# A change to a kernel

A Trainium2 kernel in Tile. Each change is traced through the code before it is run; then its result is given, and at the end why.

## The inputs

From the reference program:

~~~python
D_MODEL = 1024
BATCH = 1
SEQ = 512
DEPTH = 1
CHUNK = 64
N_MEM = 256
EPS = 1e-6
NEG_INF = -1e30
N_NORMS = 6
BRANCH_DIM = D_MODEL // 2
N_BRANCH = 3
HEAD_DIM = 64
A_Q_HEADS = BRANCH_DIM // HEAD_DIM
A_KV_HEADS = 2
A_GROUP = A_Q_HEADS // A_KV_HEADS
A_Q_DIM = A_Q_HEADS * HEAD_DIM
A_KV_DIM = A_KV_HEADS * HEAD_DIM
WINDOW = 128
WINDOW_CHUNKS = WINDOW // CHUNK
ATT_BLOCK = 128
SGU_CHUNK = 128
SGU_GROUPS = 4
SGU_DIM = BRANCH_DIM
SGU_GROUP_DIM = SGU_DIM // SGU_GROUPS
POOL_WINDOWS = (2, 4, 8, 16)
POOL_GROUPS = 4
POOL_DIM = BRANCH_DIM
POOL_GROUP_DIM = POOL_DIM // POOL_GROUPS
IN_SIZES = (A_Q_DIM, A_KV_DIM, A_KV_DIM, SGU_DIM, SGU_DIM, POOL_DIM, N_BRANCH * D_MODEL)
IN_DIM = A_Q_DIM + 2 * A_KV_DIM + 2 * SGU_DIM + POOL_DIM + N_BRANCH * D_MODEL
MEM_HEADS = 4
MEM_HEAD_DIM = 128
MEM_DIM = MEM_HEADS * MEM_HEAD_DIM
D_FF = 4 * D_MODEL
kernel_name = "hybrid_gated_parallel_streaming_trunk"
_drawn_inputs = setup_inputs
def setup_inputs(seed: int = 0) -> dict:
    key = jax.random.key(seed)
    ks = jax.random.split(key, 20)
    f32 = jnp.float32
    def dense(k, shape, fan_in):
        return jax.random.normal(k, shape, f32) * (fan_in ** -0.5)
    return {
        "x": jax.random.normal(ks[0], (BATCH, SEQ, D_MODEL), f32),
        "mem": jax.random.normal(ks[1], (BATCH, N_MEM, D_MODEL), f32),
        "g_norm": 1.0 + 0.1 * jax.random.normal(ks[2], (DEPTH, N_NORMS, D_MODEL), f32),
        "g_mem": 1.0 + 0.1 * jax.random.normal(ks[3], (DEPTH, D_MODEL), f32),
        "w_in": dense(ks[4], (DEPTH, D_MODEL, IN_DIM), D_MODEL),
        "attn_sinks": 0.5 * jax.random.normal(ks[5], (DEPTH, A_Q_HEADS), f32),
        "w_spatial": dense(ks[6], (DEPTH, SGU_GROUPS, SGU_CHUNK, SGU_CHUNK), SGU_CHUNK),
        "b_spatial": 1.0 + 0.1 * jax.random.normal(ks[7], (DEPTH, SGU_GROUPS, SGU_CHUNK), f32),
        "g_sgu": 1.0 + 0.1 * jax.random.normal(ks[8], (DEPTH, SGU_DIM), f32),
        "w_pool": dense(ks[9], (DEPTH, POOL_GROUPS, POOL_GROUP_DIM, POOL_GROUP_DIM), POOL_GROUP_DIM),
        "pool_scale": 1.0 + 0.1 * jax.random.normal(ks[10], (DEPTH, POOL_DIM), f32),
        "w_branch": dense(ks[11], (DEPTH, N_BRANCH, BRANCH_DIM, D_MODEL), BRANCH_DIM),
        "w_out": dense(ks[12], (DEPTH, D_MODEL, D_MODEL), D_MODEL),
        "w_q_mem": dense(ks[13], (DEPTH, D_MODEL, MEM_DIM), D_MODEL),
        "w_kv_mem": dense(ks[14], (DEPTH, D_MODEL, 2 * MEM_DIM), D_MODEL),
        "w_o_mem": dense(ks[15], (DEPTH, MEM_DIM, D_MODEL), MEM_DIM),
        "w_up": dense(ks[16], (DEPTH, D_MODEL, D_FF), D_MODEL),
        "w_down": dense(ks[17], (DEPTH, D_FF, D_MODEL), D_FF),
    }
def setup_inputs(seed=0):
    import zlib
    import numpy as np
    out = dict(_drawn_inputs(seed))
    spreads = {}
    factors = {'attn_sinks': 23.983}
    for name, (base, spread) in spreads.items():
        noise = np.random.default_rng([zlib.crc32(name.encode()), seed]).standard_normal(out[name].shape)
        drawn = base * np.exp(spread * noise) if base else spread * noise
        out[name] = __import__('jax').numpy.asarray(drawn.astype(out[name].dtype))
    for name, factor in factors.items():
        out[name] = (out[name] * factor).astype(out[name].dtype)
    return out
~~~

## The kernel

This version passes the check below. Parts that the changes do not touch are left out, as marked.

~~~python
import math
from contextlib import ExitStack
import numpy as np
import concourse.bass as bass
import concourse.tile as tile
from concourse import mybir
from concourse._compat import with_exitstack
F32 = mybir.dt.float32
F32R = mybir.dt.float32r
AF = mybir.ActivationFunctionType
ALU = mybir.AluOpType
AX = mybir.AxisListType
P = 128
D = 1024
S = 512
NT = S // P
KD = D // P
HALF = 256
M = 256
EPS = 1e-6
NEG = -8e30
NSLOT, NHALF, NBIG = 29, 9, 8
# ... lines 23 to 27 left out
UPK, UP0 = 4, 6
NPAIR = 4
# ... lines 30 to 35 left out
T_GATE = T_PC + 4
T_BR = T_GATE + 24
T_OUT = T_BR + 12
T_QM = T_OUT + 8
T_KM = T_QM + 4
T_VM = T_KM + 4
T_OM = T_VM + 4
T_UP = T_OM + 4
T_DN = T_UP + 32
START = (T_K, T_V, T_Q)
N_W = T_DN + 32
C_ID, C_MA, C_M0, C_RC = 0, 128, 384, 640
C_N = 656
# ... lines 49 to 55 stand in the diff
    sl = ctx.enter_context(tc.tile_pool(name="sl", bufs=1))
    pp = ctx.enter_context(tc.tile_pool(name="pp", bufs=8, space=bass.MemoryType.PSUM))
    cs = per.tile([P, C_N], F32, name="cs")
    vc = per.tile([P, V_N], F32, name="vc")
    ident = cs[:, C_ID:C_ID + P]
    ones = per.tile([P, 1], F32, name="ones")
    mhalf = per.tile([P, 4], F32, name="mhalf")
    nc.vector.memset(ones, 1.0)
    nc.vector.memset(mhalf, -0.5)
    def slot(name, dt=F32, shape=None):
        return sl.tile(shape or [P, S], dt, name=name, tag="slot", bufs=NSLOT)
    late = []
    def half(name):
        return late[0].tile([P, HALF], F32, name=name, tag="half", bufs=NHALF)
    def tiny(name):
        return sl.tile([P, 4], F32, name=name, tag=name, bufs=3)
    def pair(name, shape=None):
        return slot(name + "h", F32R, shape), slot(name + "l", F32R, shape)
    def pair_of(pool, name):
        return tuple(pool.tile([P, S], F32R, name=name + z, tag="act", bufs=2 * KD) for z in "hl")
    def bank(name="ps"):
        return pp.tile([P, 512], F32, name=name, tag="ps")
    keep = tc.keep_in_program_order
    def mm(*args, **kw):
        keep(nc.tensor.matmul(*args, **kw))
    def turn(o, i):
        keep(nc.tensor.transpose(o, i, ident))
    wdma = {}
    nparts = [0]
    def parts_of(name, shape=None):
        nparts[0] += 1
        pool, n = (late[0], NMORE) if late and nparts[0] % 4 == 0 else (wp, NRING)
        return tuple(pool.tile(shape or [P, 1024], F32R, name=f"w{c}{name}", tag=f"w{c}", bufs=n) for c in ("hi", "lo"))
    def wraw(i):
        return wp.tile([P, 1024], F32, name=f"wraw{i}", tag="wraw", bufs=2)
    def wtiles(i):
        return wraw(i), *parts_of(i)
    def wtile(i, fence=()):
        raw, hi, lo = wtiles(i)
        wdma[i] = nc.sync.dma_start(raw, wst[i]).ins
        with ExitStack() as c:
            for ins in fence:
                c.enter_context(tc.issue_after(ins))
            split(hi, lo, raw)
        return hi, lo
    def after(i, dst, src):
        with tc.issue_after(wdma[i]):
            nc.sync.dma_start(dst, src)
    def free(ins):
        return ins
    def split(hi, lo, src, order=free):
        return (order(nc.scalar.copy(hi, src)).ins,
                order(nc.vector.tensor_tensor(lo, src, hi.bitcast(F32), op=ALU.subtract)).ins)
    def split_scaled(hi, lo, src, g, order=free):
        order(nc.scalar.activation(hi, src, AF.Identity, scale=g))
        order(nc.vector.scalar_tensor_tensor(lo, src, g, hi.bitcast(F32), op0=ALU.mult, op1=ALU.subtract))
    def mm3(o, a, b, first, last):
        mm(o, lhsT=a[0], rhs=b[0], start=first, stop=False)
        mm(o, lhsT=a[0], rhs=b[1], start=False, stop=False)
        mm(o, lhsT=a[1], rhs=b[0], start=False, stop=last)
    def blk(w, j, n=P):
        return tuple(z[:, j * n:(j + 1) * n] for z in w)
    def cut(act, lo, hi):
        return tuple(z[:, lo:hi] for z in act)
    def halfcut(hf):
        return hf * HALF, (hf + 1) * HALF
    def gemm(w, act, j0, nk, ps, lo=0, hi=S):
        for k in range(nk):
            mm3(ps, blk(w, j0 + k), cut(act[k], lo, hi), k == 0, k == nk - 1)
    def sqacc(sacc, src, first, n, eng=None, order=free):
        if first:
            order(nc.scalar.activation(sacc, src, AF.Square))
        else:
            sq = half("sq") if n == HALF else slot("sq")
            order(nc.scalar.activation(sq, src, AF.Square))
            order((eng or nc.vector).tensor_tensor(sacc, sacc, sq, op=ALU.add))
    class Rstd:
        def __init__(self, sacc, n, dim=D):
            self.t = n // P
            ps = bank()
            for i in range(self.t):
                mm(ps[:, i:i + 1], lhsT=sacc[:, i * P:(i + 1) * P], rhs=ones, start=True, stop=True)
            ms, self.rs = tiny("ms"), sl.tile([P, 4], F32, name="rs", tag="rs", bufs=4)
            nc.vector.tensor_scalar(ms[:, :self.t], ps[:, :self.t], 1.0 / dim, EPS, op0=ALU.mult, op1=ALU.add)
            nc.gpsimd.tensor_tensor(self.rs[:, :self.t], ms[:, :self.t], mhalf[:, :self.t], op=ALU.pow)
        def spread(self):
            ps = bank()
            for i in range(self.t):
                mm(ps[:, i * P:(i + 1) * P], lhsT=self.rs[:, i:i + 1].broadcast_to([P, P]), rhs=ident,
                   start=True, stop=True)
            return ps[:, :self.t * P]
        def copied(self):
            n = self.t * P
            t = half("rb") if n == HALF else slot("rb")
            self.end = nc.vector.tensor_copy(t, self.spread()).ins
            return t
    with ExitStack() as c1:
        a = c1.enter_context(tc.tile_pool(name="a", bufs=1))
        def whole(name, dt=F32, shape=None):
            return a.tile(shape or [P, 4, HALF], dt, name=name, tag="s", bufs=8)
        rows2 = [a.tile([P, 2, S], F32, name=f"xr{i}", tag="wq", bufs=4) for i in range(4)]
        prob = {0: whole("s0")}
        warm, ps = slot("warm"), bank()
        nc.vector.memset(warm, 0.0)
        nc.scalar.activation(warm[:, P:2 * P], warm[:, :P], AF.Identity)
        for _ in range(WARM):
            mm(ps[:, :P], lhsT=warm[:, :P], rhs=warm[:, :P], start=True, stop=True)
        x0 = [slot(f"x0_{k}") for k in range(KD)]
        xg = [pair(f"xg{k}") for k in range(KD)]
# ... lines 165 to 190 left out
        def block(i, w=None, fence=()):
            ps = bank()
            gemm(w or wtile(i, fence), xg, 0, KD, ps)
            return ps
# ... lines 195 to 227 left out
        def products(n):
            ks = max(n - 1, 0) * P
# ... lines 230 to 238 left out
        def scores(i):
# ... lines 240 to 244 left out
            mx, ng, es, den, rd = (tiny(z) for z in ("mx", "ng", "es", "den", "rd"))
# ... lines 246 to 257 left out
        def normalised(i):
            es, den, rd = stats[i]
# ... lines 260 to 264 left out
        def turned(i):
            n, h = units[i]
            ptr[i] = tuple(whole(f"t{i}{z}", F32R, [P, 2, S]) for z in "hl")
            for kb in range(2 if n else 1):
                pt = bank()
# ... lines 270 to 272 left out
        def mixed(i):
            n, h = units[i]
            r = slice(h * 64, (h + 1) * 64)
            ks = max(n - 1, 0)
            po = bank()
# ... lines 278 to 319 left out
        for i in range(len(units) + LAG):
# ... lines 321 to 332 left out
            if i == 0:
                pt = bank()
# ... lines 335 to 358 left out
        nc.gpsimd.tensor_tensor(rsv, msv, mhalf, op=ALU.pow)
        def sub(o, p, q):
            nc.vector.tensor_tensor(o, p, q, op=ALU.subtract)
        def add(o, p, q):
            nc.vector.tensor_tensor(o, p, q, op=ALU.add)
        def mul(o, p, q):
            nc.vector.tensor_tensor(o, p, q, op=ALU.mult)
# ... lines 366 to 370 left out
        xs = {i: tuple(whole(f"x{i}{z}", F32R) for z in "hl") for i in (5, 7, 6, 3)}
        def quarters(j):
            lo, hi = rows2[j], rows2[2 + j]
# ... lines 374 to 398 left out
        wq, sg, acc, pss = {}, {}, {}, {}
        def quarter(n, ab, of="wq"):
# ... lines 401 to 411 left out
        def gready(n, i):
            if i == 1:
                src = wq[0]
            if i == 5:
                for pp in range(2):
                    add(wq[0][pp], wq[0][pp], wq[1][pp])
                src = wq[0]
            if i == 2:
                src = wq[2] = quarter(n, 2, "raw")
            if i == 6:
                src = wq[0]
            if i == 7:
                src = wq[1]
            if i == 4:
                for pp in range(2):
                    add(wq[0][pp], wq[0][pp], wq[2][pp])
                src = wq[0]
            if i == 3:
                src = quarter(n, 3, "raw")
            ws = []
# ... lines 432 to 473 left out
        def bunit(n, cc, t, ws):
# ... lines 475 to 477 left out
            if n == 0:
                acc[t, cc] = slot(f"acc{t}{cc}")
                nc.scalar.copy(acc[t, cc], ps)
            else:
                z = sg[t, cc]
                mul(z, z, ps)
                add(acc[t, cc], acc[t, cc], z)
        def bready(n, cc):
            return [wtile(T_BR + 4 * n + 2 * cc + p) for p in range(2)]
        def spatial():
            yb = quad("ybh"), quad("ybl")
            ys[1] = each(yb)
            for g in range(4):
                ps = bank()
                for n in range(NT):
                    mm(ps[:, n * P:(n + 1) * P], lhsT=vn[n][:, g * P:(g + 1) * P], rhs=wsT[:, g, :], start=True, stop=True)
                t = slot(f"sp{g}")
                nc.vector.tensor_tensor(t.rearrange("p (n i) -> p n i", n=NT), ps.rearrange("p (n i) -> p n i", n=NT),
                                        bsp[:, g:g + 1, :].broadcast_to([P, NT, P]), op=ALU.add)
                mul(t, t, u[:, g, :])
                split(*ys[1][g], t)
        def pooled():
            ps = [bank() for _ in range(4)]
            for g in range(4):
                mm(ps[g], lhsT=wpool[:, g, :], rhs=c[:, g, :], start=True, stop=True)
            yc = quad("ych"), quad("ycl")
            ys[2] = each(yc)
            for g in range(4):
                split_scaled(*ys[2][g], ps[g], vc[:, V_PS + g:V_PS + g + 1])
        mg = []
        def merged(hf):
            if not mg:
                mg.extend(pair(f"mg{k}") for k in range(KD))
            for k in range(0, KD, 2):
                pt = bank()
                for kk2 in range(2):
                    for tb in range(2):
                        turn(pt[:, kk2 * HALF + tb * P:kk2 * HALF + (tb + 1) * P],
                             acc[2 * hf + tb, k // 4][:, (k % 4 + kk2) * P:(k % 4 + kk2 + 1) * P])
                for kk2 in range(2):
                    split(*cut(mg[k + kk2], *halfcut(hf)), pt[:, kk2 * HALF:(kk2 + 1) * HALF])
        G = [1, 5, 2, 6, 7, 4, 3]
        steps = [("B", 0, 0), ("B", 0, 1), ("S",), ("P",)] + [("G", 0, i) for i in G] + [("G", 1, i) for i in G] + [
            ("B", 1, 0), ("B", 1, 1)] + [("G", 2, i) for i in G] + [("E", 0), ("E", 1)]
        got = {}
        def prepare(st):
            if st == ("B", 0, 1):
                quarters(0)
                for t in range(NT):
                    nc.vector.scalar_tensor_tensor(vn[t], vn[t], rsv[:, t:t + 1], gsg, op0=ALU.mult, op1=ALU.mult)
            if st == ("S",):
                quarters(1)
                gathered(0)
            if st[0] == "B":
                return bready(*st[1:])
            if st[0] == "G":
                return gready(*st[1:])
            if st[0] == "E":
                return bready(2, st[1])
        for n in range(-2, len(steps)):
            if n + 2 < len(steps):
                got[n + 2] = prepare(steps[n + 2])
            if n < 0:
                continue
            st = steps[n]
            if st[0] == "B":
                for t in range(NT):
                    bunit(*st[1:], t, got[n])
            if st[0] == "S":
                spatial()
            if st[0] == "P":
                pooled()
            if st[0] == "G":
                gproduct(*st[1:], got[n])
        e = got[len(steps) - 2], got[len(steps) - 1]
        for t in range(NT):
            for cc in range(2):
                bunit(2, cc, t, e[cc])
# ... lines 556 to 612 stand in the diff
        mt = {}
        def fetched(k):
            mt[k] = half(f"mt{k}")
            nc.gpsimd.dma_start(mt[k], memT[k * P:(k + 1) * P, :])
        def memory(k):
            if k + 4 < KD:
                fetched(k + 4)
            split_scaled(*mx[k], mt[k], vc[:, V_GM + k:V_GM + k + 1])
# ... lines 621 to 761 stand in the diff
        rel = {}
        def relu2(ps, i, lo, hi):
            g, a, j = i // 8, i % 8 // 4, i % 4
            if (g, a) not in rel:
                rel[g, a] = f.tile([P, NPAIR, S], F32, name=f"r{g}{a}", tag="r", bufs=2)
            z = rel[g, a][:, j, lo:hi]
            nc.scalar.activation(z, ps[:, :hi - lo], AF.Relu)
            nc.scalar.activation(z, z, AF.Square)
        def whole(name):
            return f.tile([P, 1024], F32, name=name, tag="q", bufs=8)
        qs = {}
        def loads(g, *quarters):
            for ab in quarters:
                for pp in range(2):
                    i = T_DN + 8 * g + 4 * ab[0] + 2 * ab[1] + pp
                    qs[g, ab, pp] = whole(f"q{ab[0]}{ab[1]}")
# ... lines 778 to 796 stand in the diff
            relu2(ps, j, 0, HALF)
        loads(0, (0, 0), (0, 1))
# ... lines 799 to 822 stand in the diff
            relu2(ps, i, 0, S)
        acc, sums = {}, {}
        def sub(o, p, q):
            nc.vector.tensor_tensor(o, p, q, op=ALU.subtract)
        def add(o, p, q):
            nc.vector.tensor_tensor(o, p, q, op=ALU.add)
        def halves(g, a):
            return rel[g, a][:, :, :HALF], rel[g, a][:, :, HALF:]
        def parts(src, name):
            act = parts_of(f"a{name}", [P, NPAIR, HALF])
            split(*act, src)
            return act
        def ready(g, i):
            def q(ab, pp):
                return qs[g, ab, pp]
            def new(name):
                sums[g, name] = f.tile([P, NPAIR, HALF], F32, name=name, tag="s", bufs=2)
                return sums[g, name]
            def plus(ab, of):
                for pp in range(2):
                    nc.gpsimd.dma_start(q(ab, pp), wst[T_DN + 8 * g + 4 * of[0] + 2 * of[1] + pp],
                                        accum_op=ALU.add)
            a0, a1 = halves(g, 0)
            if i == 1:
                first, second = a0, (0, 0)
            if i == 7:
                first, second = new("s3"), (0, 1)
                sub(first, a0, a1)
            if i > 1 and i != 7:
                b0, b1 = halves(g, 1)
            if i == 5:
                first, second = new("s1"), (0, 0)
                sub(first, b1, a1)
            if i == 6:
                first, second = new("s2"), (0, 0)
                add(first, sums[g, "s1"], a0)
            if i == 4:
                first, second = b1, (0, 0)
            if i == 3:
                first, second = sums[g, "s2"], (1, 1)
                sub(first, first, b0)
            if i == 2:
                first, second = b0, (1, 0)
            act, ws = parts(first, i), []
# ... lines 867 to 872 left out
            return act, ws
        def product(g, i, act, ws):
            for tb in range(2):
                ps = bank()
                for j in range(NPAIR):
                    mm3(ps, tuple(z[:, j, tb * P:(tb + 1) * P] for z in act), cut(ws[j // 2], j % 2 * 512, j % 2 * 512 + 512),
                        j == 0, j == NPAIR - 1)
                if g == 0:
                    acc[i, tb] = (slot(f"m{i}{tb}") if i not in (1, 7) else
                                  f.tile([P, S], F32, name=f"m{i}{tb}", tag="m", bufs=4))
                    nc.scalar.copy(acc[i, tb], ps)
                else:
                    add(acc[i, tb], acc[i, tb], ps)
        RESULT = {(0, 0): 2, (0, 1): 3, (1, 0): 4, (1, 1): 7}
        def combine():
            for tb in range(2):
                p = {n: acc[n, tb] for n in range(1, 8)}
                add(p[2], p[2], p[1])
# ... lines 891 to 896 left out
        xt, gy = {}, []
        def down(a, act, ws):
            for t in range(NT):
                hf, tb = divmod(t, 2)
                got, ms = [], None
                for lo, hi in ((0, 512), (512, 768), (768, 1024)) if a and t == NT - 1 else ((0, 512), (512, 1024)):
                    n, c = hi - lo, lo // 512
                    ps = bank()[:, :n]
                    for j in range(4):
                        x2 = cut(act[j], t * P, (t + 1) * P) if a else tuple(z[:, j, tb * P:(tb + 1) * P] for z in act[hf])
                        mm3(ps, x2, cut(ws[j], lo, hi), j == 0, j == 3)
                    yv = acc[RESULT[hf, c], tb][:, lo - 512 * c:hi - 512 * c]
# ... lines 909 to 915 stand in the diff
                            nc.vector.tensor_scalar_add(m2, s2, EPS)
                        else:
                            add(m2, s2, ms)
                        got.append((lo, hi, yv, yg))
                        ms = m2
# ... lines 921 to 932 stand in the diff
                steps += [("U", u - 4), ("U", u - 3), ("M", g, 1), ("U", u - 2), ("U", u - 1), ("M", g, 7)]
            steps += [("U", u), ("M", g, 5), ("U", u + 1), ("M", g, 6), ("U", u + 2), ("M", g, 4), ("U", u + 3),
                      ("M", g, 3), ("M", g, 2)]
        steps += [("C",)] + [("U", i) for i in range(28, 32)] + [("D", 0), ("D", 1)]
        def prepare(st):
            if st[0] == "U":
                return wtile(T_UP + st[1])
            if st[0] == "D":
                a = st[1]
                if a == 0:
                    gy.extend(slot(f"gy{c}") for c in range(2))
                    for c in range(2):
                        nc.sync.dma_start(gy[c], rows[0:1, 1032 + c * 512:1032 + (c + 1) * 512].broadcast_to([P, 512]))
                if a == 0:
                    act = [tuple(f.tile([P, NPAIR, HALF], F32R, name=f"e{c}", tag="q", bufs=8) for c in "hl")
                           for _ in range(2)]
                    for z, src in zip(act, halves(3, a)):
                        split(*z, src)
                else:
                    act = [pair(f"e{j}") for j in range(4)]
                    for j in range(4):
                        split(*act[j], rel[3, a][:, j, :])
                ws = [wtile(T_DN + 24 + 4 * a + j) for j in range(4)]
                if a == 0:
                    for t in range(NT):
                        xt[t] = whole(f"xt{t}")
                        nc.sync.dma_start(xt[t], xd[t * P:(t + 1) * P, :])
                return act, ws
            if st[0] == "M":
                g, i = st[1:]
                if st[1:] == (0, 1):
                    loads(0, (1, 1), (1, 0))
                got = ready(g, i)
                if i == 4 and g < 2:
                    loads(g + 1, (0, 0), (0, 1))
                if i == 2 and g < 2:
                    loads(g + 1, (1, 1), (1, 0))
                return got
        got = {}
        for n in range(-2, len(steps)):
            if n >= 0 and steps[n] == ("D", 0):
                got[n + 1] = prepare(steps[n + 1])
            if n + 2 < len(steps) and n + 2 != len(steps) - 1:
                got[n + 2] = prepare(steps[n + 2])
# ... lines 977 to 985 stand in the diff
            elif st[0] == "C":
                combine()
            else:
                down(st[1], *got.pop(n))
def _stationary(w, cols):
    k = w.shape[0] // P
    return [np.ascontiguousarray(w[:, c].reshape(k, P, P).transpose(1, 0, 2)).reshape(P, k * P) for c in cols]
def _stream(w_in, w_branch, w_out, w_q_mem, w_kv_mem, w_o_mem, w_up, w_down):
    r = np.arange
    blocks = lambda o, n: [r(o + i * P, o + (i + 1) * P) for i in range(n)]
# ... lines 996 to 1002 stand in the diff
    t += _stationary(w_in, blocks(768, 4))
    t += _stationary(w_in, blocks(1792, 4))
    for n in range(3):
        w = w_in[:, 2304 + n * D:2304 + (n + 1) * D]
        t += [two(w, 4 * a + 2 * p, c) for a in range(2) for c in range(2) for p in range(2)]
    for n in range(3):
        wb = w_branch[n]
# ... lines 1010 to 1020 stand in the diff
    return np.stack(t)
def _constants():
    c = np.zeros((P, C_N), np.float32)
    c[:, C_ID:C_ID + P] = np.eye(P)
    q = np.arange(P)[:, None] // 64
    k = np.arange(256)[None, :] // 64
    c[:, C_MA:C_MA + 256] = np.where((k <= q + 2) & (k >= q), 0.0, NEG)
    c[:, C_M0:C_M0 + 256] = np.where(k <= q, 0.0, NEG)
    c[:, C_RC:C_RC + 16] = 1.0 / (np.arange(16) + 1.0)
    return c
def kernel(**inputs):
    import concourse.bacc as bacc
    from concourse.bass_utils import run_bass_kernel_spmd
    v = {k: np.asarray(a) for k, a in inputs.items()}
    cols = lambda a: a.reshape(-1, P).T
# ... lines 1036 to 1048 stand in the diff
    nc = bacc.Bacc("TRN2", target_bir_lowering=False, num_devices=1)
    args = [nc.dram_tensor(k, a.shape, mybir.dt.from_np(a.dtype), kind="ExternalInput").ap()
            for k, a in arrays.items()]
    args.append(nc.dram_tensor("out", (S, D), F32, kind="ExternalOutput").ap())
    with tile.TileContext(nc) as tc:
        trunk(tc, *args)
    r = run_bass_kernel_spmd(nc, [arrays], core_ids=[0])
    return r.results[0]["out"][None]
~~~

## The check

Each version is built for the chip and then run in the instruction-level simulator with its race detector on. The run must end, and the outputs must be finite and agree with the reference within bounds. A version can fail by a data race, a semaphore race, a deadlock, NaN or inf, wrong values, a read of memory that it has not written, or a refusal by the build. The simulator fills memory that was never written with NaN and refuses most reads of bytes that still belong to an earlier tile. Tile gives a tile its slot at its first write; tiles of one tag take their slots in the order in which the code first writes them, while other ready work may be reordered; a deadlock over slots is found when the kernel is built. The race detector takes semaphore waits and drains, with what follows from them, as order. Queue order serves between TensorE's matmuls and transposes, except in the row-tile case below; on another engine it does not order a compute instruction's write after an earlier compute instruction's read, whatever the distance. It also counts as data races, when nothing orders them, two engines on one PSUM bank and 32-partition quadrant, reads included; two matmuls from different row tiles of one tiling mode into one bank and quadrant; and two Pool instructions in which different Q7 cores both read or both write the same 16 partitions, the cores being counted from each operand's start partition. A wait on an engine's compute instruction covers its earlier compute instructions. Most reads of SBUF or PSUM bytes last written under another tensor's name are refused, padding included.

## Change 1, to the kernel above

~~~diff
--- before.py
+++ after.py
@@ -49,7 +49,7 @@
 V_G, V_GM, V_PS = 0, 48, 56
 V_N = 60
 @with_exitstack
-def trunk(ctx: ExitStack, tc: tile.TileContext, xT, memT, wst, cst, vec, rows, wsp, wpl, out):
+def trunk(ctx: ExitStack, tc: tile.TileContext, xT, xt0, memT, wst, cst, vec, rows, wsp, wpl, out):
     nc = tc.nc
     per = ctx.enter_context(tc.tile_pool(name="per", bufs=1))
     wp = ctx.enter_context(tc.tile_pool(name="wp", bufs=1))
@@ -556,57 +556,37 @@
                 if (t, cc) == (2, 0):
                     merged(0)
     late.append(ctx.enter_context(tc.tile_pool(name="late", bufs=1)))
-    x = [slot(f"x{k}") for k in range(KD)]
-    for k in range(KD):
-        after(T_BR + 9, x[k], xT[k * P:(k + 1) * P, :])
+    x = {}
     def gvec(i, k):
         return vc[:, V_G + i * KD + k:V_G + i * KD + k + 1]
-    class Boundary:
-        def __init__(self, big, w0, act, nk, gi, xg):
-            self.big, self.w0, self.act, self.nk, self.gi, self.xg = big, w0, act, nk, gi, xg
-            self.ws, self.yg, self.sa, self.sb, self.r, self.rb, self.rx = ({} for _ in range(7))
-        def block(self, hf, d0, d1):
-            nk, per = self.nk, KD // self.nk
-            for d in range(d0, d1):
-                if hf == 0 and d % per == 0:
-                    self.ws[d // per] = wtile(self.w0 + d // per)
-                if d == 0:
-                    self.sa[hf] = half("sa")
-                if d % 4 == 0:
-                    self.yg[hf, d // 4] = self.big(f"yg{hf}{d}")
-            pss = {d: bank() for d in range(d0, d1)}
-            for ks in ((0, nk - 1), (nk - 1, nk)):
-                for d in range(d0, d1):
-                    for k in range(*ks):
-                        mm3(pss[d][:, :HALF], blk(self.ws[d // per], (d % per) * nk + k),
-                            cut(self.act[k], *halfcut(hf)), k == 0, k == nk - 1)
-            for d in range(d0, d1):
-                ps = pss[d][:, :HALF]
-                sqacc(self.sa[hf], ps, d == 0, HALF)
-                nc.scalar.activation(self.yg[hf, d // 4][:, d % 4, :], ps, AF.Identity, scale=gvec(self.gi, d))
-        def gemm(self, hf, d0=0, d1=KD):
-            for d in range(d0, d1, 2):
-                self.block(hf, d, d + 2)
-        def sums(self, hf):
-            self.r[hf] = Rstd(self.sa[hf], HALF)
-        def norm(self, hf, d0=0, d1=KD):
-            lo, hi = halfcut(hf)
-            if d0 == 0:
-                self.rb[hf] = self.r[hf].spread()
-                self.sb[hf] = half("sb")
-            rb = self.rb[hf]
-            for d in range(d0, d1):
-                yg, xs = self.yg[hf, d // 4][:, d % 4, :], x[d][:, lo:hi]
-                nc.vector.tensor_tensor(yg, yg, rb, op=ALU.mult)
-                nc.vector.tensor_tensor(xs, xs, yg, op=ALU.add)
-                split_scaled(*cut(self.xg[d], lo, hi), xs, gvec(self.gi + 1, d))
-                sqacc(self.sb[hf], xs, d == 0, HALF, nc.gpsimd)
-        def xsums(self, hf):
-            self.rx[hf] = Rstd(self.sb[hf], HALF)
+    def rstd(ss):
+        ms, rs = tiny("rm")[:, 0:1], tiny("rr")[:, 0:1]
+        nc.vector.scalar_tensor_tensor(ms, ss[:, 0:1], EPS, ss[:, 1:2], op0=ALU.add, op1=ALU.add)
+        nc.gpsimd.tensor_tensor(rs, ms, mhalf[:, 0:1], op=ALU.pow)
+        return rs
+    def squares(ss, c, src):
+        nc.scalar.activation(slot("sq"), src, AF.Square, scale=1.0 / 32, accum_out=ss[:, c:c + 1])
+    def residual(t, ss, yg):
+        rs = rstd(ss)
+        for c in range(2):
+            nc.vector.scalar_tensor_tensor(x[t][c], yg[c], rs, x[t][c], op0=ALU.mult, op1=ALU.add)
+        ss = tiny("sx")
+        for c in range(2):
+            squares(ss, c, x[t][c])
+        return rstd(ss)
+    def by_channel(hf, dst, gi):
+        for k in range(0, KD, 2):
+            pt = bank()
+            for j in range(2):
+                for tb in range(2):
+                    turn(pt[:, j * HALF + tb * P:j * HALF + (tb + 1) * P],
+                         x[2 * hf + tb][k // 4][:, (k % 4 + j) * P:(k % 4 + j + 1) * P])
+            for j in range(2):
+                split_scaled(*cut(dst[k + j], *halfcut(hf)), pt[:, j * HALF:(j + 1) * HALF], gvec(gi, k + j))
     with ExitStack() as c2:
         m = c2.enter_context(tc.tile_pool(name="m", bufs=1))
-        def big(name, dt=F32):
-            return m.tile([P, 4, HALF], dt, name=name, tag="big", bufs=NBIG)
+        def big(name, dt=F32, shape=None):
+            return m.tile(shape or [P, 4, HALF], dt, name=name, tag="big", bufs=NBIG)
         ssm = half("ssm")
         mh = [(big(f"mh{i}", F32R), big(f"ml{i}", F32R)) for i in range(2)]
         mx = [tuple(z[:, k % 4, :] for z in mh[k // 4]) for k in range(KD)]
@@ -621,141 +601,137 @@
             sqacc(ssm, mt[k], k == 0, M, nc.gpsimd)
         for k in range(4):
             fetched(k)
+        def grow(name, at):
+            g = big(name, F32, [P, 1024])
+            nc.sync.dma_start(g, rows[0:1, at:at + 1024].broadcast_to([P, 1024]))
+            return g
+        g1, ygs, sss, rx = grow("g1", 2056), {}, {}, {}
+        wout = {}
+        yg0 = [big(f"yg{i}", F32, [P, 2, S]) for i in range(2)]
+        def projected(c, t):
+            ps = bank()
+            for k in range(KD):
+                mm3(ps, cut(mg[k], t * P, (t + 1) * P), blk(wout[c, k // 2], k % 2, 512), k == 0, k == KD - 1)
+            if c == 0:
+                sss[t] = tiny("sy")
+            squares(sss[t], c, ps)
+            ygs[t, c] = slot("yg") if c else yg0[t // 2][:, t % 2, :]
+            mul(ygs[t, c], ps, g1[:, c * 512:(c + 1) * 512])
+            if c:
+                rx[t] = residual(t, sss[t], (ygs[t, 0], ygs[t, 1]))
         xm = [pair_of(m, f"xm{k}") for k in range(KD)]
-        first = Boundary(big, T_OUT, mg, KD, 1, xm)
-        for d in range(0, KD, 2):
-            first.gemm(0, d, d + 2)
-            if d == 0:
-                merged(1)
-            memory(d)
-            memory(d + 1)
-        first.gemm(1, 0, 2)
-        first.sums(0)
-        first.gemm(1, 2, 4)
-        first.norm(0, 0, 4)
+        for c in range(2):
+            for p in range(4):
+                wout[c, p] = wtile(T_OUT + 4 * c + p)
+            for t in range(NT):
+                projected(c, t)
+                if (c, t) == (0, 0):
+                    merged(1)
+                    for i in range(NT):
+                        x[i] = [slot(f"x{i}{j}") for j in range(2)]
+                        for j in range(2):
+                            nc.sync.dma_start(x[i][j], xt0[i * P:(i + 1) * P, j * 512:(j + 1) * 512])
+                memory(4 * c + t)
         rm = Rstd(ssm, M)
-        first.gemm(1, 4, 6)
-        first.norm(0, 4, 8)
-        first.gemm(1, 6, 8)
+        by_channel(0, xm, 2)
+        km = [pair(f"km{h}", [P, 2, M]) for h in range(2)]
         rbm = rm.copied()
-        qm = [pair(f"qm{h}") for h in range(4)]
-        wqm, rbx = [wtile(T_QM + h) for h in range(4)], {}
-        def qsplit(hf, h, ps):
-            t = half("qt")
-            nc.vector.tensor_tensor(t, ps[:, :HALF], rbx[hf], op=ALU.mult)
-            split(*cut(qm[h], *halfcut(hf)), t)
-        pss = [bank() for _ in range(4)]
-        for k in range(KD):
-            for h in range(4):
-                mm3(pss[h][:, :HALF], blk(wqm[h], k), cut(xm[k], 0, HALF), k == 0, k == KD - 1)
-            if k == 1:
-                first.sums(1)
-            if k == 2:
-                first.xsums(0)
-            if k == 4:
-                first.norm(1)
-        rbx[0] = first.rx[0].copied()
-        for h in range(4):
-            qsplit(0, h, pss[h])
-        km = [pair(f"km{h}", [P, 2, M]) for h in range(2)]
         def keys(h):
             ps = bank()
             gemm(wtile(T_KM + h), mx, 0, KD, ps[:, :M], 0, M)
             t = half("kt")
             nc.vector.tensor_tensor(t, ps[:, :M], rbm, op=ALU.mult)
             split(*(z[:, h % 2, :] for z in km[h // 2]), t)
+        for h in range(3):
+            keys(h)
+        by_channel(1, xm, 2)
+        keys(3)
+        sc = 1.0 / math.sqrt(128.0)
+        qm, vm, om = {}, {}, {}
+        wvm, sx, ptm = [], {}, {}
+        rsc = [per.tile([P, NT], F32, name=f"rsc{i}") for i in range(2)]
+        for t in range(NT):
+            for z, f in zip(rsc, (sc, -sc)):
+                nc.vector.tensor_scalar_mul(z[:, t:t + 1], rx[t], f)
+        def act(name, shape=None, dt=F32R):
+            return m.tile(shape or [P, S], dt, name=name, tag="act", bufs=2 * KD)
         def queries(h):
             ps = bank()
-            gemm(wqm[h], xm, 0, KD, ps[:, :HALF], HALF, S)
-            if h == 0:
-                rbx[1] = first.rx[1].copied()
-            qsplit(1, h, ps)
-        vm, wvm = [pair(f"vm{t}") for t in range(2)], []
-        pvm = {}
-        def values(t, k0, k1):
+            gemm(wtile(T_QM + h), xm, 0, KD, ps)
+            qm[h] = pair(f"qm{h}")
+            split(*qm[h], ps)
+        def mscores(t, hp):
+            sx[t, hp] = bank()
+            for j in range(2):
+                h = 2 * hp + j
+                mm3(sx[t, hp][:, j * 256:(j + 1) * 256], cut(qm[h], t * P, (t + 1) * P),
+                    tuple(z[:, j, :] for z in km[hp]), True, True)
+        def softmax(t, hp):
+            ng, den, rd = (tiny(z)[:, 0:2] for z in ("ng", "den", "rd"))
+            ps = sx[t, hp].rearrange("p (j k) -> p j k", j=2)
+            s = sx[t, hp] = act(f"sx{t}{hp}", [P, 2, M], F32) if hp else slot(f"sx{t}{hp}", F32, [P, 2, M])
+            nc.vector.tensor_reduce(ng, ps, op=ALU.max, axis=AX.X)
+            nc.vector.tensor_scalar_mul(ng, ng, rsc[1][:, t:t + 1])
+            for j in range(2):
+                nc.scalar.activation(s[:, j, :], ps[:, j, :], AF.Exp, bias=ng[:, j:j + 1], scale=rsc[0][:, t:t + 1],
+                                     accum_out=den[:, j:j + 1])
+            nc.vector.reciprocal(rd, den)
+            mul(s, s, rd.unsqueeze(2).broadcast_to([P, 2, M]))
+        def values(t):
             if not wvm:
                 wvm.extend(wtile(T_VM + i) for i in range(4))
-            if k0 == 0:
-                pvm[t] = bank()
-            for k in range(k0, k1):
-                mm3(pvm[t], cut(mx[k], t * P, (t + 1) * P), blk(wvm[k // 2], k % 2, 512), k == 0, k == KD - 1)
-            if k1 == KD:
-                split_scaled(*vm[t], pvm[t], rm.rs[:, t:t + 1])
-        sc = 1.0 / math.sqrt(128.0)
-        om = [pair(f"om{h}") for h in range(4)]
-        sx, ptm, omend = {}, {}, {}
-        def mscores(t):
-            sx[t] = [bank() for _ in range(2)]
-            for h in range(4):
-                mm3(sx[t][h // 2][:, h % 2 * 256:(h % 2 + 1) * 256], cut(qm[h], t * P, (t + 1) * P),
-                    tuple(z[:, h % 2, :] for z in km[h // 2]), True, True)
-        def softmax(t):
-            ng, den, rd = tiny("ng"), tiny("den"), tiny("rd")
-            for hp in range(2):
-                ps = sx[t][hp].rearrange("p (j k) -> p j k", j=2)
-                hs = slice(2 * hp, 2 * hp + 2)
-                s = sx[t][hp] = slot(f"sx{t}{hp}", F32, [P, 2, 256])
-                nc.vector.tensor_reduce(ng[:, hs], ps, op=ALU.max, axis=AX.X)
-                nc.vector.tensor_scalar_mul(ng[:, hs], ng[:, hs], -sc)
-                for j in range(2):
+            ps = bank()
+            for k in range(KD):
+                mm3(ps, cut(mx[k], t * P, (t + 1) * P), blk(wvm[k // 2], k % 2, 512), k == 0, k == KD - 1)
+            vm[t] = pair(f"vm{t}")
+            split_scaled(*vm[t], ps, rm.rs[:, t:t + 1])
+        def mturned(hp):
+            for j in range(2):
+                for kb in range(2):
+                    pt = bank()
+                    for t in range(NT):
+                        turn(pt[:, t * P:(t + 1) * P], sx[t, hp][:, j, kb * P:(kb + 1) * P])
                     h = 2 * hp + j
-                    nc.scalar.activation(s[:, j, :], ps[:, j, :], AF.Exp, bias=ng[:, h:h + 1], scale=sc,
-                                         accum_out=den[:, h:h + 1])
-                nc.vector.reciprocal(rd[:, hs], den[:, hs])
-                nc.vector.tensor_tensor(s, s, rd[:, hs].unsqueeze(2).broadcast_to([P, 2, 256]), op=ALU.mult)
-        def mturned(t):
-            hf, tt = divmod(t, 2)
-            if tt == 0:
-                ptm[hf] = [(big(f"pmh{hf}{kb}", F32R), big(f"pml{hf}{kb}", F32R)) for kb in range(2)]
+                    ptm[h, kb] = tuple(z(f"p{h}{kb}{i}") for i, z in enumerate([lambda n: slot(n, F32R)] * 2 if hp else [act] * 2))
+                    split(*ptm[h, kb], pt)
+        def mmixed(h):
+            po = bank()
             for kb in range(2):
-                pt = bank()
-                for h in range(4):
-                    turn(pt[:, h * P:(h + 1) * P], sx[t][h // 2][:, h % 2, kb * P:(kb + 1) * P])
-                split(*(z[:, :, tt * P:(tt + 1) * P] for z in ptm[hf][kb]), pt.rearrange("p (h i) -> p h i", h=4))
-        def mmixed(hf):
-            for h in range(4):
-                po = bank()
-                for kb in range(2):
-                    mm3(po[:, :HALF], cut(vm[kb], h * P, (h + 1) * P), tuple(z[:, h, :] for z in ptm[hf][kb]),
-                        kb == 0, kb == 1)
-                omend[hf] = split(*cut(om[h], *halfcut(hf)), po[:, :HALF])
+                mm3(po, cut(vm[kb], h * P, (h + 1) * P), ptm[h, kb], kb == 0, kb == 1)
+            om[h] = act(f"om{h}h"), act(f"om{h}l")
+            split(*om[h], po)
+        for hp in range(2):
+            for h in (2 * hp, 2 * hp + 1):
+                queries(h)
+            for t in range(NT):
+                mscores(t, hp)
+            for t in range(NT):
+                softmax(t, hp)
+        values(0)
+        mturned(0)
+        values(1)
+        for h in range(2):
+            mmixed(h)
+        mturned(1)
+        for h in range(2, 4):
+            mmixed(h)
+        g3, rx3 = grow("g3", 3080), {}
         xf = [pair(f"xf{k}") for k in range(KD)]
-        second = Boundary(big, T_OM, om, 4, 3, xf)
-        for h in range(4):
-            keys(h)
-            if h == 2:
-                first.xsums(1)
-        queries(0)
-        queries(1)
-        mscores(0)
-        softmax(0)
-        queries(2)
-        queries(3)
-        mscores(1)
-        softmax(1)
-        values(0, 0, 8)
-        mturned(0)
-        values(1, 0, 4)
-        mturned(1)
-        values(1, 4, 8)
-        mscores(2)
-        mmixed(0)
-        softmax(2)
-        mscores(3)
-        softmax(3)
-        second.gemm(0, 0, 4)
-        mturned(2)
-        second.gemm(0, 4, 6)
-        mturned(3)
-        second.gemm(0, 6, 8)
-        mmixed(1)
-        second.sums(0)
-        second.gemm(1, 0, 2)
-        second.norm(0, 0, 1)
-        for d in range(2, KD, 2):
-            second.gemm(1, d, d + 2)
-            second.norm(0, d - 1, d + 1)
-        second.norm(0, 7, 8)
+        wom = [wtile(T_OM + i) for i in range(4)]
+        omend = {}
+        for t in range(NT):
+            ss, ps, yg = tiny("sy"), [bank() for _ in range(2)], big(f"yo{t}", F32, [P, 2, S])
+            for hs in ((0, 3), (3, 4)):
+                for c in range(2):
+                    for h in range(*hs):
+                        mm3(ps[c], cut(om[h], t * P, (t + 1) * P), blk(wom[2 * c + h // 2], h % 2, 512), h == 0, h == 3)
+            for c in range(2):
+                squares(ss, c, ps[c])
+                omend[t] = nc.vector.tensor_tensor(yg[:, c, :], ps[c], g3[:, c * 512:(c + 1) * 512], op=ALU.mult).ins
+            rx3[t] = residual(t, ss, (yg[:, 0, :], yg[:, 1, :]))
+            if t == 2:
+                pass
+        by_channel(0, xf, 4)
     with ExitStack() as c3:
         f = c3.enter_context(tc.tile_pool(name="f", bufs=1))
         dr = c3.enter_context(tc.tile_pool(name="dr", bufs=1, space=bass.MemoryType.DRAM))
@@ -778,19 +754,14 @@
                     wdma[i] = nc.sync.dma_start(qs[g, ab, pp], wst[i]).ins
                     if ab == (0, 1):
                         nc.gpsimd.dma_start(qs[g, ab, pp], wst[i + 4], accum_op=ALU.add)
-        wup = [wtile(T_UP + i, omend[0 if i < 2 else 1]) for i in range(UP0)]
+        wup = [wtile(T_UP + i) for i in range(UP0)]
         pss = [bank() for _ in range(UPK)]
         for k in range(KD):
             for j in range(UPK):
                 mm3(pss[j][:, :HALF], blk(wup[j], k), cut(xf[k], 0, HALF), k == 0, k == KD - 1)
-            if k == 2:
-                second.sums(1)
-            if k == 3:
-                second.xsums(0)
-            if k == 4:
-                second.norm(1)
         for i in range(UPK):
             relu2(pss[i], i, 0, HALF)
+        by_channel(1, xf, 4)
         for j in range(UPK, UP0):
             ps = bank()
             gemm(wup[j], xf, 0, KD, ps[:, :HALF], 0, HALF)
@@ -799,24 +770,15 @@
         for j in range(UP0):
             ps = bank()
             gemm(wup[j], xf, 0, KD, ps[:, :HALF], HALF, S)
-            if j == 0:
-                second.xsums(1)
             relu2(ps, j, HALF, S)
-        rq = [per.tile([P, 4], F32, name=f"rq{hf}") for hf in range(2)]
-        rq32 = [per.tile([P, 4], F32, name=f"rqs{hf}") for hf in range(2)]
-        for hf in range(2):
-            r = second.rx[hf].rs[:, :2]
-            nc.vector.tensor_tensor(rq[hf][:, :2], r, r, op=ALU.mult)
-            nc.vector.tensor_scalar_mul(rq32[hf][:, :2], rq[hf][:, :2], 1.0 / 32)
         xd = dr.tile([S, D], F32, name="xd")
-        def xturned(t):
-            xs = whole(f"xs{t}")
+        for t in range(NT):
             for c in range(2):
-                pt = bank()
-                for j in range(4):
-                    turn(pt[:, j * P:(j + 1) * P], x[4 * c + j][:, t * P:(t + 1) * P])
-                nc.scalar.copy(xs[:, c * 512:(c + 1) * 512], pt)
-            nc.sync.dma_start(xd[t * P:(t + 1) * P, :], xs)
+                nc.sync.dma_start(xd[t * P:(t + 1) * P, c * 512:(c + 1) * 512], x[t][c])
+        rq, rq32 = (per.tile([P, NT], F32, name=z) for z in ("rq", "rq32"))
+        for t in range(NT):
+            nc.vector.tensor_tensor(rq[:, t:t + 1], rx3[t], rx3[t], op=ALU.mult)
+        nc.vector.tensor_scalar_mul(rq32, rq, 1.0 / 32)
         def up(i, w):
             ps = bank()
             gemm(w, xf, 0, KD, ps)
@@ -909,7 +871,7 @@
                     add(yv, yv, ps)
                     if a:
                         s2, m2 = tiny("s2")[:, 0:1], tiny("m2")[:, 0:1]
-                        nc.scalar.activation(slot("sq")[:, :n], yv, AF.Square, scale=rq32[hf][:, tb:tb + 1], accum_out=s2)
+                        nc.scalar.activation(slot("sq")[:, :n], yv, AF.Square, scale=rq32[:, t:t + 1], accum_out=s2)
                         yg = slot("yg")[:, :n]
                         nc.vector.tensor_tensor(yg, yv, gy[c][:, lo - 512 * c:hi - 512 * c], op=ALU.mult)
                         if ms is None:
@@ -921,12 +883,12 @@
                 if a:
                     rs, rr = tiny("rst")[:, 0:1], tiny("rr")[:, 0:1]
                     nc.gpsimd.tensor_tensor(rs, ms, mhalf[:, 0:1], op=ALU.pow)
-                    nc.vector.tensor_tensor(rr, rs, rq[hf][:, tb:tb + 1], op=ALU.mult)
+                    nc.vector.tensor_tensor(rr, rs, rq[:, t:t + 1], op=ALU.mult)
                     for lo, hi, yv, yg in got:
                         nc.vector.scalar_tensor_tensor(yv, yg, rr, xt[t][:, lo:hi], op0=ALU.mult, op1=ALU.add)
                         if hi % 512 == 0:
                             nc.sync.dma_start(out[t * P:(t + 1) * P, hi - 512:hi], acc[RESULT[hf, hi // 512 - 1], tb])
-        steps = [("X", 0), ("X", 1), ("U", 6), ("M", 0, 1), ("X", 2), ("U", 7), ("X", 3), ("M", 0, 7)]
+        steps = [("U", 6), ("M", 0, 1), ("U", 7), ("M", 0, 7)]
         for g in range(3):
             u = 8 * g + 8
             if g:
@@ -977,9 +939,7 @@
             if n < 0:
                 continue
             st = steps[n]
-            if st[0] == "X":
-                xturned(st[1])
-            elif st[0] == "U":
+            if st[0] == "U":
                 up(st[1], got.pop(n))
             elif st[0] == "M":
                 product(st[1], st[2], *got.pop(n))
@@ -996,7 +956,6 @@
     heads = [np.concatenate([r(b * 64, b * 64 + 64), r((4 + b) * 64, (4 + b) * 64 + 64)]) for b in range(4)]
     moving = lambda w: [np.ascontiguousarray(w[2 * i * P:2 * (i + 1) * P].reshape(2, P, 512).transpose(1, 0, 2))
                         .reshape(P, 1024) for i in range(4)]
-    pairs = lambda t: [np.concatenate(t[i:i + 2], axis=1) for i in range(0, len(t), 2)]
     two = lambda w, k, c: np.concatenate([w[(k + j) * P:(k + j + 1) * P, c * 512:(c + 1) * 512] for j in range(2)], axis=1)
     t = _stationary(w_in, heads + blocks(512, 2))
     t += moving(w_in[:, 1280:1792])
@@ -1010,11 +969,11 @@
         if n == 0:
             wb = wb[np.concatenate(heads)]
         t += [two(wb, 2 * p, c) for c in range(2) for p in range(2)]
-    t += _stationary(w_out, blocks(0, 8))
+    t += [two(w_out, 2 * p, c) for c in range(2) for p in range(4)]
     t += _stationary(w_q_mem, blocks(0, 4))
     t += _stationary(w_kv_mem, blocks(0, 4))
     t += moving(w_kv_mem[:, 512:])
-    t += pairs(_stationary(w_o_mem, blocks(0, 8)))
+    t += [two(w_o_mem, 2 * p, c) for c in range(2) for p in range(2)]
     t += _stationary(w_up, blocks(0, 32))
     t += [two(w_down, 8 * g + 4 * a + 2 * p, c) for g in range(3) for a in range(2) for c in range(2) for p in range(2)]
     t += [w_down[i * P:(i + 1) * P] for i in range(24, 32)]
@@ -1036,13 +995,14 @@
     w = {k: v[k][0] for k in ("w_in", "w_branch", "w_out", "w_q_mem", "w_kv_mem", "w_o_mem", "w_up", "w_down")}
     arrays = {
         "xT": np.ascontiguousarray(v["x"][0].T),
+        "xt0": np.ascontiguousarray(v["x"][0]),
         "memT": np.ascontiguousarray(v["mem"][0].T),
         "wst": _stream(**w),
         "cst": _constants(),
         "vec": np.ascontiguousarray(np.concatenate(
             [cols(v["g_norm"][0]), cols(v["g_mem"][0]), cols(v["pool_scale"][0])], axis=1)),
         "rows": np.concatenate([v["attn_sinks"][0], v["b_spatial"][0].reshape(-1), v["g_sgu"][0],
-                                v["g_norm"][0, 5]])[None, :],
+                                v["g_norm"][0, 5], v["g_norm"][0, 1], v["g_norm"][0, 3]])[None, :],
         "wsp": np.ascontiguousarray(v["w_spatial"][0].transpose(2, 0, 1)),
         "wpl": np.ascontiguousarray(v["w_pool"][0].transpose(1, 0, 2)),
     }
~~~

### Trace

1. The diff, hunk by hunk.
 - `trunk` gains the DRAM argument `xt0`; `arrays` adds it after `xT`.
 - Residual `x` becomes token-major: `x[t][c]`, eight "slot" tiles loaded from `xt0`. `Boundary` goes; `rstd`, `squares`, `residual` and `by_channel` come, using the tiny tags "rm", "rr", "sx", "sy" (3 buffers each).
 - The memory section is rewritten: `projected(c, t)`, `g1`/`g3` rows in tag "big", unnormalised `qm`, per-token scales `rsc`, softmax per head pair, `om`/`ptm` in "act" and "slot".
 - The up projection loses its fences and interleaved norms; `rq` becomes `[P, NT]`; `xd` is stored straight from `x`.
 - `down` indexes `rq32[:, t:t + 1]`; the "X" steps go.
 - Host: `two` packing for `w_out` and `w_o_mem`; `rows` gains norms 1 and 3.

2. Host order and offsets. `arrays` runs xT, xt0, memT, wst, cst, vec, rows, wsp, wpl, and `trunk` takes the same order. `rows` has 8 + 512 + 512 = 1032, then norm 5 up to 2056, norm 1 up to 3080, norm 3 up to 4104. `grow("g1", 2056)` and `grow("g3", 3080)` land exactly.

3. Weight tiles. `T_OUT + 4 * c + p` holds `two(w_out, 2p, c)`: rows 2p and 2p+1, columns of half c. `blk(wout[c, k // 2], k % 2, 512)` picks row block k. For `w_o_mem`, `wom[2 * c + h // 2]` with `h % 2` matches `for c ... for p in range(2)`. The counts 8 and 4 are unchanged, so later `T_` indices hold.

4. Arithmetic of the norm. `scale=1.0 / 32` inside Square gives y²/1024, the accumulated sum over both halves is the mean square, and `scalar_tensor_tensor` adds (ss0 + EPS) + ss1. The power −0.5 follows on Pool, SBUF only. The value is right. `squares` reads PSUM and writes SBUF, which ScalarE may do.

5. Softmax scale. Scores are unnormalised by a positive factor `rx[t]` per token, which is a partition in `mscores`. The max times −sc·rx is the bias and sc·rx the scale. That agrees with normalised queries.

6. Tag "rr", 3 buffers, two tiles per `residual`. For t = 0..3 the tiles are #1..#8 and `rx[t]` are #2, #4, #6, #8. Is #7 stuck while #2, #4, #6 are held? The readers of #2 are the `tensor_scalar_mul(z[:, t:t + 1], rx[t], f)` writes into `rsc`, whose inputs are ready once #2 is written. They may run early, as they write no tile of a contested tag. So #7 gets its slot; `rx3` with `rq` works the same way.

7. Tag "sy", also 3 buffers: `return sl.tile([P, 4], F32, name=name, tag=name, bufs=3)`. How long does each live? `if c == 0: sss[t] = tiny("sy")`, then `squares(sss[t], c, ps)`. The loop is `for c in range(2): ... for t in range(NT): projected(c, t)`, so the visits are (0,0), (0,1), (0,2), (0,3), (1,0), and so on.
 - (0,0): sy#1 first written, column 0.
 - (0,1): sy#2. (0,2): sy#3. All three buffers are now taken.
 - (0,3): sy#4 needs a buffer. sy#1 is still to be written in column 1 by `squares` at (1,0) and read by `rstd(ss)` inside `residual(0, ...)`. It is free only after those.

8. Can (1,0) run ahead of the blocked (0,3)? The matmuls of (1,0) can: banks number 8 and the PE chain follows the matmuls of (0,3), not its activation. The ScalarE activation of (1,0) is `nc.scalar.activation(slot("sq"), src, AF.Square, ..., accum_out=ss[:, c:c + 1])`. It first-writes a tile of tag "slot". The activation of (0,3) also first-writes an earlier "slot" tile, and that same instruction is the one waiting for sy#4.

9. Tiles of one tag get their slots in code order. So the "sq" of (1,0) cannot take a slot until the "sq" of (0,3) has been written. The chain is: activation (0,3) waits for sy#1's release; release waits for `rstd` in `residual(0)`; that waits for activation (1,0) writing column 1; that waits for its "sq" slot behind activation (0,3). The cycle is closed, and no number of free "slot" buffers opens it, for NSLOT = 29 does not enter into it.

10. Does anything break the cycle? No other code draws from "sy" before this point in printed lines, and the later `tiny("sy")` in the `T_OM` loop comes after. In that later loop both halves of one t are finished before the next, so three buffers suffice there. The fault is confined to the c-outer loop.

11. Remaining places, briefly. "big" has 8 buffers: mh/ml 4, g1, two yg0 make 7, g3 the eighth; `yo` follows releases of mh, g1 and yg0. `om` takes "act" buffers (16) after `xm` and `sx`/`ptm` users end, in code order. `by_channel(1, xf, 4)` moved into the up section is a reader of `x` in "slot" tiles, and the `xd` stores read `x` afterwards without writing it. `for z, f in zip(...)` rebinds `f`, but `f` is assigned to the pool before any pool use.

12. Weighing. The slot cycle of steps 7 to 9 holds on every schedule and is met while the kernel is built, before any value, race or NaN could appear. No operand illegality was found that the build would refuse earlier. The forecast is a deadlock over the "sy" and "slot" tags, found at build.

Verdict before the run: it deadlocks (chance of passing: 4 in 100).

### Result

The version deadlocked.

~~~text
DeadlockException: Deadlock detected!
Tile sy_3041 (needed by I-3043, InstActivation from kernel.py::568) is waiting for a slot of tag 'sy' (without tag= or offset=, a tile's tag is its name) of pool 'sl' (bufs=3); all of that tag's slots are held by sy_2883, sy_2969, sy_3005.
Tile wraw72_3798 (needed by I-3801, InstDMACopy from kernel.py::95) is waiting for a slot of tag 'wraw' of pool 'wp' (bufs=2); all of that tag's slots are held by wraw70_3786, wraw71_3792.
Tile whi70_3787 (needed by I-3790, InstTensorCopy from kernel.py::107) is waiting for a slot of tag 'whi' of pool 'wp' (bufs=6); all of that tag's slots are held by whi62_3512, whi63_3547, whi64_3650, whi66_3326, whi67_3361, whi68_3396.
If the tiles on a line above must be live at the same time, raise bufs= for their tag or give some of them another tag.
  line 1013, in kernel: with tile.TileContext(nc) as tc:
~~~

## Trying a fix

Steps 7 to 9 found it. `sy_3041` is the fourth `tiny("sy")`, needed by I-3043, the Square of (0,3); `sy_2883`, `sy_2969` and `sy_3005` are tokens 0 to 2. The `wraw72` and `whi70` lines follow behind it. Tag "sy" needs four buffers.

~~~diff
--- before.py
+++ after.py
@@ -68,6 +68,6 @@
     def half(name):
         return late[0].tile([P, HALF], F32, name=name, tag="half", bufs=NHALF)
-    def tiny(name):
-        return sl.tile([P, 4], F32, name=name, tag=name, bufs=3)
+    def tiny(name, bufs=3):
+        return sl.tile([P, 4], F32, name=name, tag=name, bufs=bufs)
     def pair(name, shape=None):
         return slot(name + "h", F32R, shape), slot(name + "l", F32R, shape)
@@ -614,5 +614,5 @@
                 mm3(ps, cut(mg[k], t * P, (t + 1) * P), blk(wout[c, k // 2], k % 2, 512), k == 0, k == KD - 1)
             if c == 0:
-                sss[t] = tiny("sy")
+                sss[t] = tiny("sy", 4)
             squares(sss[t], c, ps)
             ygs[t, c] = slot("yg") if c else yg0[t // 2][:, t % 2, :]
@@ -721,5 +721,5 @@
         omend = {}
         for t in range(NT):
-            ss, ps, yg = tiny("sy"), [bank() for _ in range(2)], big(f"yo{t}", F32, [P, 2, S])
+            ss, ps, yg = tiny("sy", 4), [bank() for _ in range(2)], big(f"yo{t}", F32, [P, 2, S])
             for hs in ((0, 3), (3, 4)):
                 for c in range(2):
~~~

All four tiles of the first pass over c can then be live, so the Square of (0,3) no longer waits for `residual(0, ...)`. Both users of the tag ask for the same count. The cost is one small tile in pool "sl", whose space total is not printed. Tag "rr" still has three buffers for four kept results and relies on early reads by `rsc` and `rq`; a later fault may also have been hidden. Success is likelier than not. Chance of passing: 72 in 100.

The patched version passed the check.

The run confirms that a fourth "sy" buffer is enough to build the kernel and pass, though the patched version was not run on a chip. The patch cures the fault for the check and gives up no part of the change; it costs one more small buffer. Tag "rr" kept three buffers and passed, so the early reads that step 6 expects sufficed. Moving the column loop inside would also bound the live sums, but it would keep all eight `wout` weight pairs in use across the tokens, and it was not tried.

## Why change 1 failed

The rule given with the check is that a tile takes its slot at its first write, tiles of one tag in code order. A slot comes back only after the last use of its tile. Before the change, `Boundary` kept one running sum per half in `self.sa[hf] = half("sa")`, two tiles for each `Boundary`, of a tag with `NHALF` = 9 buffers, so no small tile per `t` had to wait for a second column half.

On a chip. The build stops while the instructions are being ordered, so no program exists and nothing reaches a chip.

The trace in hindsight. Steps 7 to 9 decided it: three buffers, four accumulators live across the outer `c` loop, and the "sq" order that closes the cycle.

Step 11's count of "big" holds: mh and ml make four, g1 and the two yg0 bring it to seven, and g3 takes the eighth of eight buffers. The four `yo` tiles that follow need releases of earlier tiles, as the step says.

Step 6 closed "rr" by free reordering of the `rsc` and `rq` reads. The failing run's message did not bear on it, but the patched version leaves that tag at three buffers and was built, which supports the step. Step 11 overstates the wait of `om` on tag "act": after `xm`, the four `sx` tiles of `hp` = 1 and the eight `ptm` tiles of `hp` = 0 leave four of the 16 buffers for `om[0]` and `om[1]`, so only `om[2]` and `om[3]` need a buffer from `sx` or `ptm`. The patched version was built with no stall there.

To carry over. When a loop nest is turned so that the half index is outermost, count how many per-token tiles stay live between the halves and compare that with the tag's `bufs`, following any other tag that the releasing instruction must first-write.
